# Denominator columns folded into the mLSTM value products, with PSUM banks 2, 3, 4, 5 and 7 reassigned in the chunk step

A Trainium2 kernel in raw Bass, reviewed for correctness before it was run.

## The reference

~~~python
import math
import jax, jax.numpy as jnp
from jax import lax
import numpy as np
D_MODEL = 1024
BATCH = 1
SEQ = 1024
DEPTH = 1
M_HEADS = 4
M_QK_DIM = 128
M_V_DIM = 256
M_QK = M_HEADS * M_QK_DIM
M_WIDTH = M_HEADS * M_V_DIM
M_CHUNK = 64
CONV_WIDTH = 4
A_HEADS = 8
A_HEAD_DIM = 64
A_V_DIM = 2 * A_HEAD_DIM
A_QK = A_HEADS * 2 * A_HEAD_DIM
A_WIDTH = A_HEADS * A_V_DIM
Q_BLOCK = 128
ROPE_THETA = 500000.0
ROPE_DIMS = A_HEAD_DIM // 4
EPS = 1e-6
SPLIT_SIZES = (2 * M_QK, M_WIDTH, 4 * M_HEADS, M_WIDTH, M_WIDTH, A_QK, A_QK, A_WIDTH, A_WIDTH, 2 * D_MODEL)
IN_COLS = sum(SPLIT_SIZES)
kernel_name = "hybrid_mlstm_diffattn_gated_block"
def _rmsnorm(x, g):
    xf = x.astype(jnp.float32)
    y = xf * lax.rsqrt(jnp.mean(xf * xf, axis=-1, keepdims=True) + EPS)
    return (y * g.astype(jnp.float32)).astype(x.dtype)
def _rope_partial(x):
    S = x.shape[-2]
    half = ROPE_DIMS // 2
    inv = ROPE_THETA ** (-jnp.arange(0, ROPE_DIMS, 2, dtype=jnp.float32) / ROPE_DIMS)
    ang = jnp.arange(S, dtype=jnp.float32)[:, None] * inv[None, :]
    cos, sin = jnp.cos(ang), jnp.sin(ang)
    xf = x.astype(jnp.float32)
    x1, x2, rest = xf[..., :half], xf[..., half:ROPE_DIMS], xf[..., ROPE_DIMS:]
    out = jnp.concatenate([x1 * cos - x2 * sin, x2 * cos + x1 * sin, rest], axis=-1)
    return out.astype(x.dtype)
def _centred_dwconv(x, w, b):
    C = x.shape[-1]
    left = CONV_WIDTH // 2
    y = lax.conv_general_dilated(x, w[:, None, :].astype(x.dtype), window_strides=(1,),
                                 padding=[(left, CONV_WIDTH - 1 - left)],
                                 dimension_numbers=('NWC', 'WIO', 'NWC'), feature_group_count=C)
    return y + b.astype(x.dtype)
def _mlstm_chunkwise(q, k, v, i_pre, log_f):
    N, H, S, dk = q.shape
    dv = v.shape[-1]
    L = M_CHUNK
    nc = S // L
    f32 = jnp.float32
    q = q.astype(f32) * (dk ** -0.5)
    def chunk(t):
        return jnp.moveaxis(t.astype(f32).reshape(t.shape[:2] + (nc, L) + t.shape[3:]), 2, 0)
    qc, kc, vc, ic = chunk(q), chunk(k), chunk(v), chunk(i_pre)
    ac = jnp.cumsum(chunk(log_f), axis=-1)
    causal = jnp.tril(jnp.ones((L, L), dtype=bool))
    def body(carry, xs):
        C, n, m = carry
        qb, kb, vb, ib, ab = xs
        D = ab[..., :, None] - ab[..., None, :] + ib[..., None, :]
        D = jnp.where(causal, D, -jnp.inf)
        inter = ab + m[..., None]
        mj = jnp.maximum(inter, jnp.max(D, axis=-1))
        w_inter = jnp.exp(inter - mj)
        s = jnp.einsum('nhjd,nhsd->nhjs', qb, kb) * jnp.exp(D - mj[..., None])
        num = w_inter[..., None] * jnp.einsum('nhjd,nhde->nhje', qb, C) + jnp.einsum('nhjs,nhse->nhje', s, vb)
        den = w_inter * jnp.einsum('nhjd,nhd->nhj', qb, n) + jnp.sum(s, axis=-1)
        h = num / jnp.maximum(jnp.abs(den), jnp.exp(-mj))[..., None]
        A = ab[..., -1]
        g = A[..., None] - ab + ib
        m_new = jnp.maximum(A + m, jnp.max(g, axis=-1))
        wk = jnp.exp(g - m_new[..., None])
        decay = jnp.exp(A + m - m_new)
        C_new = decay[..., None, None] * C + jnp.einsum('nhs,nhsd,nhse->nhde', wk, kb, vb)
        n_new = decay[..., None] * n + jnp.einsum('nhs,nhsd->nhd', wk, kb)
        return (C_new, n_new, m_new), h
    init = (jnp.zeros((N, H, dk, dv), f32), jnp.zeros((N, H, dk), f32), jnp.zeros((N, H), f32))
    _, hs = lax.scan(body, init, (qc, kc, vc, ic, ac))
    return jnp.moveaxis(hs, 0, 2).reshape(N, H, S, dv)
def _diff_attention(q, k, v, lam):
    B, H, _, S, dh = q.shape
    nb = S // Q_BLOCK
    scale = dh ** -0.5
    qb = jnp.moveaxis(q.reshape(B, H, 2, nb, Q_BLOCK, dh), 3, 0)
    def block(qblk):
        s = jnp.einsum('bhcqd,bhckd->bhcqk', qblk, k).astype(jnp.float32) * scale
        p = jax.nn.softmax(s, axis=-1)
        a = p[:, :, 0] - lam * p[:, :, 1]
        return jnp.einsum('bhqk,bhke->bhqe', a, v.astype(jnp.float32))
    out = lax.map(block, qb)
    return jnp.moveaxis(out, 0, 2).reshape(B, H, S, 2 * dh).astype(v.dtype)
def _layer(x, layer_idx, pre_g, w_in, conv_w, conv_b, gate_b, m_norm_g, lambda_qk, a_norm_g,
           w_branch_m, w_branch_a, b_merge, w_out, post_g):
    B, S, _ = x.shape
    xn = _rmsnorm(x, pre_g)
    proj = xn @ w_in
    cuts = [int(c) for c in np.cumsum(SPLIT_SIZES)[:-1]]
    m_qk, m_v, m_g, m_o, m_z, a_q, a_k, a_v, a_z, g_merge = jnp.split(proj, cuts, axis=-1)
    m_qk = jax.nn.silu(_centred_dwconv(m_qk, conv_w, conv_b))
    mq, mk = jnp.split(m_qk, 2, axis=-1)
    mq = mq.reshape(B, S, M_HEADS, M_QK_DIM).transpose(0, 2, 1, 3)
    mk = mk.reshape(B, S, M_HEADS, M_QK_DIM).transpose(0, 2, 1, 3)
    mv = m_v.reshape(B, S, M_HEADS, M_V_DIM).transpose(0, 2, 1, 3)
    gates = (m_g.reshape(B, S, 4, M_HEADS) + gate_b).astype(jnp.float32).transpose(2, 0, 3, 1)
    i_fw, f_fw, i_bw, f_bw = gates[0], gates[1], gates[2], gates[3]
    q2 = jnp.concatenate([mq, jnp.flip(mq, 2)], axis=0)
    k2 = jnp.concatenate([mk, jnp.flip(mk, 2)], axis=0)
    v2 = jnp.concatenate([mv, jnp.flip(mv, 2)], axis=0)
    i2 = jnp.concatenate([i_fw, jnp.flip(i_bw, -1)], axis=0)
    lf2 = jax.nn.log_sigmoid(jnp.concatenate([f_fw, jnp.flip(f_bw, -1)], axis=0))
    h2 = _mlstm_chunkwise(q2, k2, v2, i2, lf2)
    h = h2[:B] + jnp.flip(h2[B:], 2)
    h = _rmsnorm(h.transpose(0, 2, 1, 3), m_norm_g.reshape(M_HEADS, M_V_DIM)).astype(x.dtype)
    h_a = jax.nn.sigmoid(m_o) * h.reshape(B, S, M_WIDTH) * jax.nn.silu(m_z)
    aq = _rope_partial(a_q.reshape(B, S, A_HEADS, 2, A_HEAD_DIM).transpose(0, 2, 3, 1, 4))
    ak = _rope_partial(a_k.reshape(B, S, A_HEADS, 2, A_HEAD_DIM).transpose(0, 2, 3, 1, 4))
    av = a_v.reshape(B, S, A_HEADS, A_V_DIM).transpose(0, 2, 1, 3)
    lam_init = 0.8 - 0.6 * math.exp(-0.3 * layer_idx)
    lq = lambda_qk.astype(jnp.float32)
    lam = jnp.exp(jnp.sum(lq[0] * lq[1])) - jnp.exp(jnp.sum(lq[2] * lq[3])) + lam_init
    o = _diff_attention(aq, ak, av, lam)
    o = _rmsnorm(o, a_norm_g).astype(jnp.float32) * (1.0 - lam_init)
    o = o.astype(x.dtype).transpose(0, 2, 1, 3).reshape(B, S, A_WIDTH)
    h_b = o * jax.nn.silu(a_z)
    g = jax.nn.sigmoid(g_merge + b_merge)
    g_a, g_b = jnp.split(g, 2, axis=-1)
    y = g_a * (h_a @ w_branch_m) + g_b * (h_b @ w_branch_a)
    out = y @ w_out
    return x + _rmsnorm(out, post_g)
def setup_inputs(seed: int = 0) -> dict:
    key = jax.random.key(seed)
    ks = jax.random.split(key, 16)
    f32 = jnp.float32
    nrm = lambda k, shp, s: (jax.random.normal(k, shp, f32) * s)
    x = nrm(ks[0], (BATCH, SEQ, D_MODEL), 1.0)
    pre_norm_g = 1.0 + nrm(ks[1], (DEPTH, D_MODEL), 0.02)
    w_in = nrm(ks[2], (DEPTH, D_MODEL, IN_COLS), D_MODEL ** -0.5)
    conv_w = nrm(ks[3], (DEPTH, CONV_WIDTH, 2 * M_QK), CONV_WIDTH ** -0.5)
    conv_b = nrm(ks[4], (DEPTH, 2 * M_QK), 0.02)
    f_base = jnp.linspace(3.0, 6.0, M_HEADS, dtype=f32)
    zero = jnp.zeros((M_HEADS,), f32)
    gate_base = jnp.stack([zero, f_base, zero, f_base])[None]
    gate_b = gate_base + nrm(ks[5], (DEPTH, 4, M_HEADS), 0.1)
    m_norm_g = 1.0 + nrm(ks[6], (DEPTH, M_WIDTH), 0.02)
    lambda_qk = nrm(ks[7], (DEPTH, 4, A_HEAD_DIM), 0.1)
    a_norm_g = 1.0 + nrm(ks[8], (DEPTH, A_V_DIM), 0.02)
    w_branch_m = nrm(ks[9], (DEPTH, M_WIDTH, D_MODEL), M_WIDTH ** -0.5)
    w_branch_a = nrm(ks[10], (DEPTH, A_WIDTH, D_MODEL), A_WIDTH ** -0.5)
    b_merge = nrm(ks[11], (DEPTH, 2 * D_MODEL), 0.02)
    w_out = nrm(ks[12], (DEPTH, D_MODEL, D_MODEL), D_MODEL ** -0.5)
    post_norm_g = 1.0 + nrm(ks[13], (DEPTH, D_MODEL), 0.02)
    return {"x": x, "pre_norm_g": pre_norm_g, "w_in": w_in, "conv_w": conv_w, "conv_b": conv_b,
            "gate_b": gate_b, "m_norm_g": m_norm_g, "lambda_qk": lambda_qk, "a_norm_g": a_norm_g,
            "w_branch_m": w_branch_m, "w_branch_a": w_branch_a, "b_merge": b_merge, "w_out": w_out,
            "post_norm_g": post_norm_g}
def reference(x, pre_norm_g, w_in, conv_w, conv_b, gate_b, m_norm_g, lambda_qk, a_norm_g,
              w_branch_m, w_branch_a, b_merge, w_out, post_norm_g):
    for l in range(DEPTH):
        x = _layer(x, l, pre_norm_g[l], w_in[l], conv_w[l], conv_b[l], gate_b[l], m_norm_g[l],
                   lambda_qk[l], a_norm_g[l], w_branch_m[l], w_branch_a[l], b_merge[l], w_out[l],
                   post_norm_g[l])
    return x
_drawn_inputs = setup_inputs
def setup_inputs(seed=0):
    import zlib
    import numpy as np
    out = dict(_drawn_inputs(seed))
    spreads = {}
    factors = {'conv_b': 7.969, 'm_norm_g': 7.125, 'a_norm_g': 4.69, 'b_merge': 8.0, 'post_norm_g': 3.88}
    for name, (base, spread) in spreads.items():
        noise = np.random.default_rng([zlib.crc32(name.encode()), seed]).standard_normal(out[name].shape)
        drawn = base * np.exp(spread * noise) if base else spread * noise
        out[name] = __import__('jax').numpy.asarray(drawn.astype(out[name].dtype))
    for name, factor in factors.items():
        out[name] = (out[name] * factor).astype(out[name].dtype)
    return out
~~~

## The kernel before

This version passed the check below.

Parts that the change does not touch are left out, as marked.

~~~python
import math
from contextlib import ExitStack
import numpy as np
import concourse.bass as bass
from concourse import mybir
P = 128
D = 1024
S = 1024
KT = D // P
ST = S // P
HALF = 512
MH, MQK, MV = 4, 128, 256
NC = S // P
AH, AD, AV = 8, 64, 128
CONV = 4
THETA, ROPE = 500000.0, AD // 4
EPS = 1e-6
LAM_INIT = 0.8 - 0.6 * math.exp(-0.3 * 0)
MASKED = -1e30
SPLITS = (2 * MH * MQK, MH * MV, 4 * MH, MH * MV, MH * MV, 2 * AH * AD, 2 * AH * AD, AH * AV, AH * AV, 2 * D)
C_MQK, C_MV, C_MG, C_MO, C_MZ, C_AQ, C_AK, C_AV, C_AZ, C_GM, IN_COLS = (
    int(c) for c in np.cumsum((0,) + SPLITS))
G_M = 8
G_A = G_M + 8 * MH
G_GL = G_A + 4 * (AH - 1)
G_G = G_GL + 4
G_FA = G_G + 8
G_FB = G_FA + KT
G_O = G_FB + KT
G_END = G_O + KT
F32 = mybir.dt.float32
F32R = mybir.dt.float32r
ALU = mybir.AluOpType
ACT = mybir.ActivationFunctionType
AX_X = mybir.AxisListType.X
PASSES = ((0, 0), (0, 1), (1, 0))
K_ID, K_REV, K_MASK, K_COS, K_SIN = 0, P, 2 * P, 4 * P, 4 * P + S
K_END = 4 * P + 2 * S
Q_M, Q_B, Q_WINTER, Q_EMJ, Q_WK = range(5)
ROWS = 32 + MH
V_CW, V_CB, V_MG = 0, CONV * 2 * MH, (CONV + 1) * 2 * MH
V_BM, V_AG, V_PG = V_MG + KT, V_MG + 3 * KT, V_MG + 3 * KT + 1
V_ROWS = V_PG + KT
PREP_DVE = ("wg_zero", "wg_hi", "wg_lo", "ident_r", "mask_r", "vecs", "conv0", "again", "bmerge", "post_g", "pick",
# ... lines 45 to 47 left out
PREP_ACT = ("lam_exp", "exp_f", "ln_f", "decay", "w_inter", "emj", "w_k")
N_SMALL = 14
# ... lines 50 to 57 left out
V_ROUND = (0, 3)
# ... lines 59 to 63 left out
def hybrid_block(nc, x, pre_norm_g, w_in, conv_w, conv_b, gate_b, m_norm_g, lambda_qk, a_norm_g,
                 w_branch_m, w_branch_a, b_merge, w_out, post_norm_g, consts, out):
    ctx = ExitStack()
    with ctx:
        def sb(name, shape, dt=F32, at=ctx):
            return at.enter_context(nc.sbuf_tensor(name, shape, dt))
        def sem(name):
            return ctx.enter_context(nc.semaphore(name))
        def signal(name, per_head=1, base=0):
            return Signal(sem(name), per_head, base)
        spill_m = nc.dram_tensor("spill_m", [2, KT, P, S], F32, kind="Internal").ap()
        spill_a = nc.dram_tensor("spill_a", [2, KT, P, S], F32, kind="Internal").ap()
        spill_g = nc.dram_tensor("spill_g", [2 * KT, P, S], F32, kind="Internal").ap()
# ... lines 77 to 133 left out
        lamt = sb("lamt", [P, 2, AD], at=p_scope)
        lams = sb("lams", [P, 4], at=p_scope)
        masks_f = sb("masks_f", [P, 2, P], at=p_scope)
        vrows = sb("vector_rows", [V_ROWS, P], at=p_scope)
        p_scope.close()
        m_scope = ExitStack()
        qT = sb("q_split", [P, 2, S], F32R, at=m_scope)
        kT = sb("k_split", [P, 2, S], F32R, at=m_scope)
        kseq = sb("k_seq", [P, NC, P], at=m_scope)
        vS = sb("v_split", [P, 2, NC, MV], F32R, at=m_scope)
        ab = sb("sigmoid_work", [P, 2, S], at=m_scope)
        zg = sb("gate_z", [P, 2, S], at=m_scope)
        hacc = sb("h_sum", [P, NC, MV], at=m_scope)
        wt = sb("w_exp", [P, 2, P], at=m_scope)
        ptf = sb("pt_f32", [P, 2, P], at=m_scope)
        pt = sb("pt_split", [P, 2, 2, P], F32R, at=m_scope)
        kw = sb("kw_split", [P, 2, 2, P], F32R, at=m_scope)
        num = sb("num", [P, 2, MV], at=m_scope)
        cf = sb("state_f32", [P, 2, MV + 2], at=m_scope)
        cs = sb("state_split", [P, 2, 2, MV + 2], F32R, at=m_scope)
        dg = sb("diag", [P, 2, P], at=m_scope)
        dsm = sb("den", [P, 4, 2], at=m_scope)
        hc = sb("head_cols", [P, 16, 5], at=m_scope)
        hd = sb("head_decay", [P, 16], at=m_scope)
        hg = sb("head_gain", [P, 2], at=m_scope)
        hstat = sb("h_stat", [P, 2, NC], at=m_scope)
        hst = sb("hT_f32", [P, HALF], at=m_scope)
        hsp0 = sb("hT_split", [P, 2, HALF], F32R, at=m_scope)
        hsp = [hsp0[:], ab[:, 1].rearrange("p (i s) -> p i s", i=2).bitcast(F32R)]
        m_scope.close()
        a_scope = ExitStack()
# ... lines 165 to 195 left out
        ps = ctx.enter_context(nc.psum_tensor("ps", [P, 8, HALF], F32))
# ... lines 197 to 227 left out
        pthi_done = signal("pthi_done", 8)
        ptlo_done = signal("ptlo_done", 8)
        kwhi_done = signal("kwhi_done", 7)
        kwlo_done = signal("kwlo_done", 7)
        inter_done = signal("inter_done", 7)
        intra_done = signal("intra_done", 8)
        upd_done = signal("upd_done", 7)
        intersc_done = signal("intersc_done", 7)
        num_done = signal("num_done", 8)
        den_chain = signal("den_chain", 40)
        h_done = signal("h_done", 8)
        state_done = signal("state_done", 7)
        chi_done = signal("chi_done", 7)
        clo_done = signal("clo_done", 7)
        gate_dve = signal("gate_dve", 12)
        gate_act = signal("gate_act", 10)
        conv_dve = signal("conv_dve", 14)
        conv_act = signal("conv_act", 6)
        qk_hi = signal("qk_hi", 2)
# ... lines 247 to 294 left out
        def _(sp):
            def load_weights(base, per_head, h, j, src, col0):
                assert per_head % 2 == 0
                g, b = tile_no(base, per_head, h, j)
                if not (isinstance(g, int) and g < 2):
                    sp.wait_ge(w_split, 2 * g - 2)
                    if not isinstance(g, int):
                        sp.sem_inc(step_begun, 1)
                sp.dma_start(raw[b][:], src[:, :, bass.ds(col0, P)]).then_inc(raw_loaded[b], 16)
            for t in range(4):
                sp.dma_start(xin[t], x_v[t]).then_inc(x_loaded[t], 16)
# ... lines 306 to 323 left out
            for dst, src in small:
                sp.dma_start(dst, src, allow_slow_non_contiguous=True).then_inc(small_loaded, 16)
            assert len(small) == N_SMALL
            for j in range(2):
# ... lines 328 to 431 left out
        def _(pool):
# ... lines 433 to 442 left out
            def rope(hh, n):
                for half in range(2):
# ... lines 445 to 450 left out
                    pool.wait_ge(rope_done, 3 * turn + 2)
                    pool.tensor_tensor(own, own, other, ALU.add).then_inc(rope_done, 1)
            def with_rope(base, per_head, h, j, hh):
                split_weights(base, per_head, h, j)
# ... lines 455 to 475 left out
        def _(pe):
            def proj_half(base, per_head, h, j, half, moving=xs, amid=None):
                g, b = tile_no(base, per_head, h, j)
                if half == 0:
# ... lines 480 to 489 left out
                mm.then_inc(proj_done, 1)
            def product(dst, st, mv, start=True, stop=True):
                for n, (a, b) in enumerate(PASSES):
                    mm = pe.matmul(dst, st(a), mv(b), start=(start and n == 0), stop=(stop and n == 2))
                return mm
            def product_exact(dst, st, mv_one):
                for a in range(2):
                    mm = pe.matmul(dst, st(a), mv_one, start=(a == 0), stop=(a == 1))
# ... lines 498 to 540 left out
            def tr_round(h, k, srcs, first=False):
                bank = (7, 2)[k % 2]
                if not first:
                    pe.wait_ge(tr_read.sem, tr_read.after(h, k) - 2)
                for q, src in enumerate(srcs):
                    mm = pe.transpose(ps[:, bank, q * P:(q + 1) * P], src, ident[:])
# ... lines 547 to 558 left out
            def m_scores(h, t):
                if t == 0:
                    pe.wait_ge(qk_lo.sem, qk_lo.after(h, 1))
                    pe.wait_ge(tr_read.sem, tr_read.after(h - 1, 9))
                for r in range(2):
                    c = chunk(r, t)
                    sl = slice(c * P, (c + 1) * P)
                    product(ps[:, 2, r * P:(r + 1) * P], lambda a: kT[:, a, sl], lambda b: qT[:, b, sl])
                pe.wait_ge(diag_done.sem, diag_done.after(h, t))
                if t > 0:
                    pe.wait_ge(w_done.sem, w_done.after(h, t - 1))
                pe.matmul(ps[:, 3, 0:2 * P], ident_r[:], mask_r[:].rearrange("p r j -> p (r j)"),
                          start=True, stop=False)
                pe.matmul(ps[:, 3, 0:2 * P], ones[:], dg[:].rearrange("p r j -> p (r j)"),
                          start=False, stop=True).then_inc(score_done.sem, 1)
            def m_products(h, t):
                if t > 0:
                    pe.wait_ge(clo_done.sem, clo_done.after(h, t - 1))
                    pe.wait_ge(den_chain.sem, den_chain.after(h, 5 * t - 4))
                    for r in range(2):
                        c = chunk(r, t)
                        sl = slice(c * P, (c + 1) * P)
                        product(ps[:, 5, r * MV:(r + 1) * MV], lambda a: qT[:, a, sl], lambda b: cs[:, b, r, 0:MV])
                        mm = product(ps[:, 7, 4 + 2 * r:6 + 2 * r], lambda a: qT[:, a, sl],
                                     lambda b: cs[:, b, r, MV:MV + 2])
                    mm.then_inc(inter_done.sem, 1)
                    pe.wait_ge(num_done.sem, num_done.after(h, t - 1))
                pe.wait_ge(ptlo_done.sem, ptlo_done.after(h, t))
                if t == 0:
                    pe.wait_ge(tr_read.sem, tr_read.after(h - 1, 9))
                for r in range(2):
                    c = chunk(r, t)
                    product(ps[:, 4, r * MV:(r + 1) * MV], lambda a: pt[:, a, r, :], lambda b: vS[:, b, c, :])
                    mm = product_exact(ps[:, 7, 2 * r:2 * r + 2], lambda a: pt[:, a, r, :], ones_r[:])
                mm.then_inc(intra_done.sem, 1)
                if t < NC - 1:
                    pe.wait_ge(kwlo_done.sem, kwlo_done.after(h, t))
                    if t > 0:
                        pe.wait_ge(state_done.sem, state_done.after(h, t - 1))
                    for r in range(2):
                        c = chunk(r, t)
                        product(ps[:, 6, r * MV:(r + 1) * MV], lambda a: kw[:, a, r, :], lambda b: vS[:, b, c, :])
                        mm = product_exact(ps[:, 7, 8 + 2 * r:10 + 2 * r], lambda a: kw[:, a, r, :], ones_r[:])
                    mm.then_inc(upd_done.sem, 1)
            def h_rounds(h, e):
                for i in range(2):
                    tr_round(h, 2 * e + i, [hacc[:, c, e * P:(e + 1) * P] for c in range(4 * i, 4 * i + 4)],
                             first=(e == 0))
            def m_head(h, last):
                proj_half(G_M, 8, h, 0, 0, amid=lambda: v_rounds(h - 1, 1))
                m_scores(h, 0)
                for t in range(NC):
                    proj_half(G_M, 8, h, (t + 1) // 2, (t + 1) % 2)
                    m_products(h, t)
                    if t < NC - 1:
                        m_scores(h, t + 1)
                proj_half(G_M, 8, h, 4, 1)
                proj_half(G_M, 8, h, 5, 0)
                pe.wait_ge(den_chain.sem, den_chain.after(h, 5 * (NC - 1) + 1))
                pe.wait_ge(hs_done.sem, hs_done.after(h))
                h_rounds(h, 0)
                proj_half(G_M, 8, h, 5, 1)
                h_rounds(h, 1)
                for half in range(2):
                    proj_half(G_M, 8, h, 6, half)
                proj_half(G_M, 8, h, 7, 0, amid=None if last else lambda: v_rounds(h, 0))
                proj_half(G_M, 8, h, 7, 1, amid=None if last else lambda: k_rounds(h))
            pe.wait_ge(prep_dve, prep_dve_at("col_bw"))
# ... lines 627 to 665 left out
            def squares(h, n):
                pe.wait_ge(a_osq.sem, a_osq.after(h, n))
                pe.matmul(ps[:, 7, 2 * P:4 * P], ones[:], osq[:], start=True, stop=True).then_inc(a_ss.sem, 1)
            def a_head(h, first, last):
                def filler(n, amid=None):
                    if not last:
                        proj_half(G_A, 4, h, n // 2, n % 2, amid=amid)
# ... lines 673 to 751 left out
        def _(dve):
# ... lines 753 to 757 left out
            dve.memset(eps[:], EPS).then_inc(consts_set, 1)
            dve.memset(ones[:], 1.0).then_inc(consts_set, 1)
            dve.memset(rawa[:], 0.0).then_inc(consts_set, 1)
            dve.memset(r_reset[:], 1.0).then_inc(consts_set, 1)
# ... lines 762 to 765 left out
            dve.wait_ge(consts_set, 4)
            dve.tensor_copy(ones_r[:], ones[:, 0:2]).then_inc(consts_set, 1)
            starts = r_reset[:].rearrange("m (c j) -> m c j", j=P)[:, :, 0]
            dve.memset(starts, 0.0).then_inc(consts_set, 1)
# ... lines 770 to 831 left out
            def conv_taps(hn, j):
# ... lines 833 to 838 left out
                dve.tensor_scalar(y, src[:, 0:S], hcv[:, j, 0:1], hcv[:, j, CONV:CONV + 1],
                                  ALU.mult, ALU.add).then_inc(conv_dve.sem, 1)
                for w in range(1, CONV):
                    dve.wait_ge(conv_dve.sem, conv_dve.after(hn, n + w - 1))
                    dve.scalar_tensor_tensor(y, src[:, w:w + S], hcv[:, j, w:w + 1], y,
                                             ALU.mult, ALU.add).then_inc(conv_dve.sem, 1)
                dve.wait_ge(conv_dve.sem, conv_dve.after(hn, n + CONV - 1))
                dve.scalar_tensor_tensor(qkf[:, j], y, -1.0, y, ALU.mult, ALU.min).then_inc(conv_dve.sem, 1)
# ... lines 847 to 858 left out
            def v_low(hn, e):
                for i in range(2):
                    dve.wait_ge(tr_hi.sem, tr_hi.after(hn, 2 * e + i))
                    dve.tensor_tensor(vS[:, 1, 4 * i:4 * i + 4, e * P:(e + 1) * P],
                                      ps[:, (7, 2)[i], :].rearrange("p (c d) -> p c d", c=4),
                                      vS[:, 0, 4 * i:4 * i + 4, e * P:(e + 1) * P].bitcast(F32),
                                      ALU.subtract).then_inc(tr_read.sem, 1)
            gate_rows(r_i, 0, ("i_fw", "i_bw"))
            gate_rows(r_f, 1, ("f_fw", "f_bw"))
# ... lines 868 to 901 left out
            mark(dve.tensor_copy(col[:, 0:NC], cols_ps[:, :, :, 0:MH]), "col_fw")
            mark(dve.tensor_copy(colrev[:], cols_ps[:, :, :, 32:ROWS]), "col_rev")
            mark(dve.tensor_copy(decay[:], ps[:, 7, 256:256 + 16 * MH].rearrange("p (m c) -> p m c", m=MH)), "decay_all")
            dve.wait_ge(prep_pe, 5)
            mark(dve.tensor_copy(col[:, NC:2 * NC], ps[:, 7, 0:NC * 5 * MH].rearrange(
                "p (c q m) -> p c q m", c=NC, q=5)), "col_bw")
            after_step("col_bw")
            conv_logsig(0, 1)
            v_low(0, 0)
            conv_final(0, 1)
            qk_low(0, 0)
            qk_low(0, 1)
            v_low(0, 1)
            def gate_abs(h, e, part):
                g, _ = tile_no(G_M, 8, h, 2 * e + part)
                dve.wait_ge(proj_read, 2 * g + 2)
                src = rawb[:] if part == 0 else zg[:, e]
                if part == 1 and e == 0:
                    dve.wait_ge(spilled_m[1], 16 * (2 * h + 1))
                if part == 0 and e == 1:
                    dve.wait_ge(gate_dve.sem, gate_dve.after(h, 5))
                dve.scalar_tensor_tensor(ab[:, part], src, -1.0, src, ALU.mult, ALU.min).then_inc(gate_dve.sem, 1)
            def gate_logsig(h, e, part):
                n = 6 * e + 2 * part
# ... lines 926 to 929 left out
                if part == 1:
                    dve.wait_ge(gate_dve.sem, gate_dve.after(h, n + 1))
                    dve.tensor_tensor(ab[:, 1], ab[:, 0], ab[:, 1], ALU.add).then_inc(gate_dve.sem, 1)
            def gate_final(h, e):
                dve.wait_ge(gate_act.sem, gate_act.after(h, 5 * e + 4))
# ... lines 935 to 946 left out
            def m_step(h, t):
                if t < NC - 1:
                    diagonals(h, t + 1)
                dve.wait_ge(w_done.sem, w_done.after(h, t))
                if t > 0:
                    dve.wait_ge(ptlo_done.sem, ptlo_done.after(h, t - 1))
                dve.tensor_tensor(ptf[:], ps[:, 2, 0:2 * P].rearrange("p (r j) -> p r j", r=2), wt[:],
                                  ALU.mult).then_inc(ptf_done.sem, 1)
                dve.wait_ge(pthi_done.sem, pthi_done.after(h, t))
                dve.tensor_tensor(pt[:, 1], ptf[:], pt[:, 0].bitcast(F32), ALU.subtract).then_inc(ptlo_done.sem, 1)
                if t < NC - 1:
                    dve.wait_ge(kwhi_done.sem, kwhi_done.after(h, t))
# ... lines 959 to 968 left out
                elif t == 4:
                    gate_abs(h, 0, 1)
                elif t == 5:
                    gate_logsig(h, 0, 1)
                elif t == 6:
                    gate_final(h, 0)
                    gate_abs(h, 1, 0)
                elif t == 7:
                    gate_logsig(h, 1, 0)
                dve.wait_ge(intra_done.sem, intra_done.after(h, t))
                intra = ps[:, 4, :].rearrange("p (r e) -> p r e", r=2)
                if t > 0:
                    dve.wait_ge(intersc_done.sem, intersc_done.after(h, t - 1))
                    dve.tensor_tensor(num[:], intra, num[:], ALU.add).then_inc(num_done.sem, 1)
                else:
                    dve.tensor_copy(num[:], intra).then_inc(num_done.sem, 1)
                if t < NC - 1:
                    dve.wait_ge(upd_done.sem, upd_done.after(h, t))
                    upd = ps[:, 6, :].rearrange("p (r e) -> p r e", r=2)
                    nup = ps[:, 7, 8:12].rearrange("p (r two) -> p r two", r=2)
                    if t == 0:
                        dve.tensor_copy(cf[:, :, 0:MV], upd)
                        d = dve.tensor_copy(cf[:, :, MV:MV + 2], nup)
                    else:
                        dve.wait_ge(clo_done.sem, clo_done.after(h, t - 1))
                        for r in range(2):
                            dve.scalar_tensor_tensor(cf[:, r, 0:MV], cf[:, r, 0:MV], hd[:, 8 * r + t:8 * r + t + 1],
                                                     upd[:, r], ALU.mult, ALU.add)
                            d = dve.scalar_tensor_tensor(cf[:, r, MV:MV + 2], cf[:, r, MV:MV + 2],
                                                         hd[:, 8 * r + t:8 * r + t + 1], nup[:, r], ALU.mult, ALU.add)
                    d.then_inc(state_done.sem, 1)
                dve.tensor_copy(dsm[:, 0], ps[:, 7, 0:4].rearrange("p (r two) -> p r two", two=2)[:, :, 0]) \
                    .then_inc(den_chain.sem, 1)
                dve.wait_ge(den_chain.sem, den_chain.after(h, 5 * t))
                if t > 0:
                    for r in range(2):
                        d = dve.scalar_tensor_tensor(dsm[:, 1, r:r + 1], ps[:, 7, 4 + 2 * r:5 + 2 * r],
                                                     hc[:, 8 * r + t, Q_WINTER:Q_WINTER + 1], dsm[:, 0, r:r + 1],
                                                     ALU.mult, ALU.add)
                    d.then_inc(den_chain.sem, 1)
                else:
                    dve.tensor_copy(dsm[:, 1], dsm[:, 0]).then_inc(den_chain.sem, 1)
                dve.wait_ge(den_chain.sem, den_chain.after(h, 5 * t + 1))
                dve.tensor_scalar(dsm[:, 0], dsm[:, 1], -1.0, None, ALU.mult).then_inc(den_chain.sem, 1)
                dve.wait_ge(den_chain.sem, den_chain.after(h, 5 * t + 2))
                for r in range(2):
                    d = dve.scalar_tensor_tensor(dsm[:, 2, r:r + 1], dsm[:, 1, r:r + 1],
                                                 hc[:, 8 * r + t, Q_EMJ:Q_EMJ + 1], dsm[:, 0, r:r + 1],
                                                 ALU.max, ALU.max)
                d.then_inc(den_chain.sem, 1)
                dve.wait_ge(den_chain.sem, den_chain.after(h, 5 * t + 3))
                dve.reciprocal(dsm[:, 3], dsm[:, 2]).then_inc(den_chain.sem, 1)
                if t < NC - 1:
                    dve.wait_ge(chi_done.sem, chi_done.after(h, t))
                    dve.tensor_tensor(cs[:, 1], cf[:], cs[:, 0].bitcast(F32), ALU.subtract).then_inc(clo_done.sem, 1)
                dve.wait_ge(den_chain.sem, den_chain.after(h, 5 * t + 4))
                dve.wait_ge(num_done.sem, num_done.after(h, t))
                if t > 0:
                    dve.wait_ge(h_done.sem, h_done.after(h, t - 1))
                for r in range(2):
                    c = chunk(r, t)
                    if t < NC // 2:
                        d = dve.tensor_scalar(hacc[:, c], num[:, r], dsm[:, 3, r:r + 1], None, ALU.mult)
                    else:
                        d = dve.scalar_tensor_tensor(hacc[:, c], num[:, r], dsm[:, 3, r:r + 1], hacc[:, c],
                                                     ALU.mult, ALU.add)
                d.then_inc(h_done.sem, 1)
            def h_out(h, e):
                for k in (2 * e, 2 * e + 1):
                    i = k % 2
                    dve.wait_ge(tr_done.sem, tr_done.after(h, k))
                    if k > 0:
                        dve.wait_ge(hsplit_done.sem, hsplit_done.after(h, k - 1))
                    dve.tensor_tensor(hst[:], ps[:, (7, 2)[k % 2], :], zg[:, e, i * HALF:(i + 1) * HALF],
                                      ALU.mult).then_inc(tr_read.sem, 1)
                    dve.wait_ge(hsp_hi.sem, hsp_hi.after(h, k))
                    dve.tensor_tensor(hsp[i][:, 1], hst[:], hsp[i][:, 0].bitcast(F32), ALU.subtract) \
# ... lines 1046 to 1109 left out
            def mix(h, q):
                b = q % 2
                dve.wait_ge(a_exp.sem, a_exp.after(h, 2 * q + 1))
                dve.reciprocal(rden[:, 0], den[:, b]).then_inc(a_mix.sem, 1)
                dve.wait_ge(a_mix.sem, a_mix.after(h, 4 * q))
                dve.tensor_scalar(rden[:, 1, 0:1], rden[:, 0, 1:2], neglam[:], None, ALU.mult).then_inc(a_mix.sem, 1)
                if q >= 2:
                    dve.wait_ge(a_tr.sem, a_tr.after(h, round_of(q - 2, 1)))
                dve.tensor_scalar(am[b][:], pr[:, 0], rden[:, 0, 0:1], None, ALU.mult).then_inc(a_mix.sem, 1)
                dve.wait_ge(a_mix.sem, a_mix.after(h, 4 * q + 2))
                dve.scalar_tensor_tensor(am[b][:], pr[:, 1], rden[:, 1, 0:1], am[b][:], ALU.mult,
                                         ALU.add).then_inc(a_mix.sem, 1)
            def maxima(h, q):
                for c in range(2):
# ... lines 1124 to 1193 left out
            def merge(n, base):
                with dve.Fori(0, KT // 2) as c:
                    for par in range(2):
# ... lines 1197 to 1209 left out
                        else:
                            dve.tensor_tensor(fw[:], fw[:], fb[:], ALU.mult).then_inc(f_product, 1)
                            dve.wait_ge(f_product, i + 2)
                            dve.tensor_tensor(yd, yd, fw[:], ALU.add).then_inc(f_y, 1)
                            dve.wait_ge(y_hi, 2 * c + par + 1)
                            dve.tensor_tensor(ys[:, 1, bass.ds(2 * c + par, 1), :].rearrange("p one s -> p (one s)"), yd,
# ... lines 1216 to 1232 left out
            for t in range(ST):
                dve.scalar_tensor_tensor(orow[:, t], orow[:, t], tail_stat[:, t:t + 1], xres[:, t],
                                         ALU.mult, ALU.add).then_inc(o_out, 1)
        @block.scalar
        def _(act):
            def mark(ins, name):
                assert name in PREP_ACT
                ins.then_inc(prep_act, 1)
            def read_half(base, per_head, h, j, half, dst, scale=1.0, bias=None):
                g, _ = tile_no(base, per_head, h, j)
                act.wait_ge(proj_done, 2 * g + half + 1)
                if bias is None:
                    act.activation(dst, ps[:, half, :], ACT.Copy, scale=scale).then_inc(proj_read, 1)
                else:
                    act.activation(dst, ps[:, half, :], ACT.Identity, bias=bias).then_inc(proj_read, 1)
            def exp_ln(t, sig, waits_own):
                act.activation(t, t, ACT.Exp).then_inc(sig, 1)
                act.wait_ge(sig, waits_own)
                act.activation(t, t, ACT.Ln, bias=1.0).then_inc(sig, 1)
# ... lines 1252 to 1255 left out
            def x_high(t):
                for i in range(2):
                    act.wait_ge(x_tr, 2 * t + i + 1)
                    act.activation(xs[:, 0, 4 * i:4 * i + 4, t * P:(t + 1) * P],
                                   ps[:, 2 + 2 * (t % 2) + i, :].rearrange("p (k s) -> p k s", k=4),
                                   ACT.Copy).then_inc(x_hi, 1)
            act.wait_ge(consts_set, 1)
            for t in range(ST):
# ... lines 1264 to 1268 left out
                act.wait_ge(x_stat, 3 * t + 2)
                act.activation(xstat[:, 1, t:t + 1], xstat[:, 1, t:t + 1], ACT.Exp, scale=-0.5).then_inc(x_stat, 1)
                if t > 0:
                    x_high(t - 1)
# ... lines 1273 to 1276 left out
            def conv_exp(hn, j):
                act.wait_ge(conv_dve.sem, conv_dve.after(hn, 10 + 2 * j))
                act.activation(qkf[:, j], qkf[:, j], ACT.Exp).then_inc(conv_act.sem, 1)
            def qk_high(hn, j):
                act.wait_ge(conv_dve.sem, conv_dve.after(hn, 11 + 2 * j))
                act.activation((qT, kT)[j][:, 0], qkf[:, j], ACT.Copy).then_inc(qk_hi.sem, 1)
            def read_conv(base, per_head, h, hn, j, tile):
                for half in range(2):
# ... lines 1285 to 1288 left out
            def k_rows(h):
                for i in range(2):
                    act.wait_ge(tr_done.sem, tr_done.after(h, 6 + i))
                    act.activation(kseq[:, 4 * i:4 * i + 4], ps[:, (7, 2)[i], :].rearrange("p (c d) -> p c d", c=4),
                                   ACT.Copy).then_inc(tr_read.sem, 1)
            def v_high(h, e):
                for i in range(2):
                    act.wait_ge(tr_done.sem, tr_done.after(h, 4 + 4 * e + i))
                    act.activation(vS[:, 0, 4 * i:4 * i + 4, e * P:(e + 1) * P],
                                   ps[:, (7, 2)[i], :].rearrange("p (c d) -> p c d", c=4),
                                   ACT.Copy).then_inc(tr_hi.sem, 1)
            def read_gate(base, per_head, h, j, half, n, buf, bias):
                if half == 0 and not (isinstance(n, int) and n < 2):
# ... lines 1302 to 1356 left out
            def gate_exp(h, e):
                act.wait_ge(gate_dve.sem, gate_dve.after(h, 6 * e + 4))
                act.activation(ab[:, 1], ab[:, 1], ACT.Exp).then_inc(gate_act.sem, 1)
            def read_oz(h, n):
                j, half = divmod(n, 2)
# ... lines 1362 to 1368 left out
                else:
                    read_rope(G_M, 8, h, 0, 2 * j, half)
            def m_step(h, t, last):
                act.wait_ge(score_done.sem, score_done.after(h, t))
                if t == 0:
                    act.wait_ge(hcols.sem, hcols.after(h, 0))
                else:
                    act.wait_ge(ptf_done.sem, ptf_done.after(h, t - 1))
                for r in range(2):
                    a = act.activation(wt[:, r], ps[:, 3, r * P:(r + 1) * P], ACT.Exp,
                                       bias=hc[:, 8 * r + t, Q_B:Q_B + 1])
                a.then_inc(w_done.sem, 1)
                act.wait_ge(ptf_done.sem, ptf_done.after(h, t))
                if t > 0:
                    act.wait_ge(intra_done.sem, intra_done.after(h, t - 1))
                act.activation(pt[:, 0], ptf[:], ACT.Copy).then_inc(pthi_done.sem, 1)
                if t < NC - 1:
                    if t > 0:
                        act.wait_ge(upd_done.sem, upd_done.after(h, t - 1))
                    else:
                        act.wait_ge(tr_read.sem, tr_read.after(h - 1, 7))
                    for r in range(2):
                        a = act.activation(kw[:, 0, r], kseq[:, chunk(r, t)], ACT.Copy,
# ... lines 1392 to 1400 left out
                    gate_exp_ln(h, 1, 0)
                if t < NC - 1:
                    read_oz(h, t + 1)
                else:
                    read_qk(h, 0, 0, last)
                if t > 0:
                    act.wait_ge(inter_done.sem, inter_done.after(h, t - 1))
                    act.wait_ge(h_done.sem, h_done.after(h, t - 1))
                    for r in range(2):
                        a = act.activation(num[:, r], ps[:, 5, r * MV:(r + 1) * MV], ACT.Copy,
                                           scale=hc[:, 8 * r + t, Q_WINTER:Q_WINTER + 1])
                    a.then_inc(intersc_done.sem, 1)
                if t < NC - 1:
                    act.wait_ge(state_done.sem, state_done.after(h, t))
                    act.activation(cs[:, 0], cf[:], ACT.Copy).then_inc(chi_done.sem, 1)
            own = (slice(0, AD), slice(AD, P))
            def k_high(hh):
                act.wait_ge(rope_done, 3 * (4 * hh + 3) + 3)
                for c in range(2):
                    act.activation(ks[own[c], c, 0], qkf[own[c], 1], ACT.Copy).then_inc(a_qk_hi.sem, 1)
            def q_high(hh, comps=(0, 1)):
                for c in comps:
                    act.activation(qs[own[c], c], qkf[own[c], 0], ACT.Copy).then_inc(a_qk_hi.sem, 1)
            def read_rope(base, per_head, h, hh, n, half):
                if half == 0 and not is_zero(hh):
# ... lines 1426 to 1428 left out
            def m_head(h, last):
# ... lines 1430 to 1438 left out
                act.wait_ge(hs_act.sem, hs_act.after(h, 0))
                act.activation(hstat[:, 1], hstat[:, 0], ACT.Ln, bias=eps[:], scale=1.0 / MV).then_inc(hs_act.sem, 1)
                act.wait_ge(hs_act.sem, hs_act.after(h, 1))
                act.activation(hstat[:, 1], hstat[:, 1], ACT.Exp, scale=-0.5).then_inc(hs_act.sem, 1)
                gate_exp_ln(h, 1, 1)
                read_qk(h, 0, 1, last)
                gate_exp(h, 1)
                read_qk(h, 1, 0, last)
                for e in range(2):
                    for k in (2 * e, 2 * e + 1):
                        i = k % 2
                        act.wait_ge(tr_read.sem, tr_read.after(h, k))
                        act.wait_ge(spilled_m[i], 16 * (2 * h + (e + 1)))
                        act.activation(hsp[i][:, 0], hst[:], ACT.Copy).then_inc(hsp_hi.sem, 1)
                        act.wait_ge(hsplit_done.sem, hsplit_done.after(h, k))
                        act.dma_start(spill_m[:, bass.ds(2 * h + e, 1), :, i * HALF:(i + 1) * HALF].rearrange(
# ... lines 1455 to 1483 left out
            def exps(h, q, comps=(0, 1)):
# ... lines 1485 to 1487 left out
                for c in comps:
                    act.wait_ge(a_max.sem, a_max.after(h, 2 * q + c))
                    act.activation(pr[:, c], ps[:, 2 + 2 * c:4 + 2 * c, :].rearrange("p b k -> p (b k)"), ACT.Exp,
                                   bias=nmax[:, b, c:c + 1], accum_out=den[:, b, c:c + 1]).then_inc(a_exp.sem, 1)
            def high_round(h, k, dst):
                act.wait_ge(a_tr.sem, a_tr.after(h, k))
                act.activation(dst, ps[:, 6, :].rearrange("p (k s) -> p k s", k=4), ACT.Copy).then_inc(a_tr_hi.sem, 1)
            def at_dst(q, i):
                return at_s[:, 0, 4 * i:4 * i + 4, (q % 2) * P:(q % 2 + 1) * P]
            def o_read(h, n):
                act.wait_ge(a_pv.sem, a_pv.after(h, n))
                if n > 0:
                    act.wait_ge(a_ost.sem, a_ost.after(h, 2 * (n - 1)))
                act.activation(of[:], ps[:, 7, 0:2 * P], ACT.Copy).then_inc(a_of.sem, 1)
            def o_rstd(h, n):
                act.wait_ge(a_ss.sem, a_ss.after(h, n))
# ... lines 1504 to 1506 left out
                act.wait_ge(a_rs.sem, a_rs.after(h, 2 * n))
                act.activation(ors[:], ors[:], ACT.Exp, scale=-0.5).then_inc(a_rs.sem, 1)
            def o_high(h, n):
                act.wait_ge(a_ost.sem, a_ost.after(h, 2 * n + 1))
                act.wait_ge(spilled_a, 16 * (4 * h + (n + 1)))
                act.activation(osp[:, 0], ost[:], ACT.Copy).then_inc(a_ohi.sem, 1)
            def a_head(h, first, last):
                def read_filler(n):
# ... lines 1515 to 1535 left out
                for q in range(ST):
# ... lines 1537 to 1559 left out
                    if q == 1:
                        act.wait_ge(a_gate_dve.sem, a_gate_dve.after(h, 1))
                        act.activation(aw[:], aw[:], ACT.Exp).then_inc(a_gate_act.sem, 1)
                    if q in (2, 4):
                        o_high(h, q // 2 - 1)
# ... lines 1565 to 1624 left out
_INS = ["x", "pre_norm_g", "w_in", "conv_w", "conv_b", "gate_b", "m_norm_g", "lambda_qk", "a_norm_g",
# ... lines 1626 to 1643 left out
def kernel(**inputs):
# ... lines 1645 to 1649 left out
    args = [nc.dram_tensor(n, a.shape, mybir.dt.from_np(a.dtype), kind="ExternalInput").ap()
            for n, a in arrays.items()]
    out = nc.dram_tensor("out", (1, S, D), F32, kind="ExternalOutput").ap()
# ... lines 1653 to 1656 left out
~~~

## The change

The change removes the separate two-column matmuls that produced the mLSTM denominator. The value operand `vS` gains two columns that hold one (zero in its low part), so the intra product yields numerator and denominator together, and the inter product takes all `MV + 2` state columns at once. Each direction's product then needs a bank of its own, so the exponent matrix moves into the upper half of bank 2, which frees bank 3, and bank 7 takes the second intra product. The DVE denominator chain shrinks from five signals a step to three.

~~~diff
--- before.py
+++ after.py
@@ -139,21 +139,21 @@
         m_scope = ExitStack()
         qT = sb("q_split", [P, 2, S], F32R, at=m_scope)
         kT = sb("k_split", [P, 2, S], F32R, at=m_scope)
         kseq = sb("k_seq", [P, NC, P], at=m_scope)
-        vS = sb("v_split", [P, 2, NC, MV], F32R, at=m_scope)
+        vS = sb("v_split", [P, 2, NC, MV + 2], F32R, at=m_scope)
         ab = sb("sigmoid_work", [P, 2, S], at=m_scope)
         zg = sb("gate_z", [P, 2, S], at=m_scope)
         hacc = sb("h_sum", [P, NC, MV], at=m_scope)
         wt = sb("w_exp", [P, 2, P], at=m_scope)
         ptf = sb("pt_f32", [P, 2, P], at=m_scope)
         pt = sb("pt_split", [P, 2, 2, P], F32R, at=m_scope)
         kw = sb("kw_split", [P, 2, 2, P], F32R, at=m_scope)
-        num = sb("num", [P, 2, MV], at=m_scope)
+        num = sb("num", [P, 2, MV + 2], at=m_scope)
         cf = sb("state_f32", [P, 2, MV + 2], at=m_scope)
         cs = sb("state_split", [P, 2, 2, MV + 2], F32R, at=m_scope)
         dg = sb("diag", [P, 2, P], at=m_scope)
-        dsm = sb("den", [P, 4, 2], at=m_scope)
+        dsm = sb("den", [P, 3, 2], at=m_scope)
         hc = sb("head_cols", [P, 16, 5], at=m_scope)
         hd = sb("head_decay", [P, 16], at=m_scope)
         hg = sb("head_gain", [P, 2], at=m_scope)
         hstat = sb("h_stat", [P, 2, NC], at=m_scope)
@@ -233,9 +233,9 @@
         intra_done = signal("intra_done", 8)
         upd_done = signal("upd_done", 7)
         intersc_done = signal("intersc_done", 7)
         num_done = signal("num_done", 8)
-        den_chain = signal("den_chain", 40)
+        den_chain = signal("den_chain", 24)
         h_done = signal("h_done", 8)
         state_done = signal("state_done", 7)
         chi_done = signal("chi_done", 7)
         clo_done = signal("clo_done", 7)
@@ -564,42 +564,35 @@
                     c = chunk(r, t)
                     sl = slice(c * P, (c + 1) * P)
                     product(ps[:, 2, r * P:(r + 1) * P], lambda a: kT[:, a, sl], lambda b: qT[:, b, sl])
                 pe.wait_ge(diag_done.sem, diag_done.after(h, t))
-                if t > 0:
-                    pe.wait_ge(w_done.sem, w_done.after(h, t - 1))
-                pe.matmul(ps[:, 3, 0:2 * P], ident_r[:], mask_r[:].rearrange("p r j -> p (r j)"),
+                pe.matmul(ps[:, 2, 2 * P:4 * P], ident_r[:], mask_r[:].rearrange("p r j -> p (r j)"),
                           start=True, stop=False)
-                pe.matmul(ps[:, 3, 0:2 * P], ones[:], dg[:].rearrange("p r j -> p (r j)"),
+                pe.matmul(ps[:, 2, 2 * P:4 * P], ones[:], dg[:].rearrange("p r j -> p (r j)"),
                           start=False, stop=True).then_inc(score_done.sem, 1)
             def m_products(h, t):
                 if t > 0:
                     pe.wait_ge(clo_done.sem, clo_done.after(h, t - 1))
-                    pe.wait_ge(den_chain.sem, den_chain.after(h, 5 * t - 4))
+                    pe.wait_ge(num_done.sem, num_done.after(h, t - 1))
                     for r in range(2):
                         c = chunk(r, t)
                         sl = slice(c * P, (c + 1) * P)
-                        product(ps[:, 5, r * MV:(r + 1) * MV], lambda a: qT[:, a, sl], lambda b: cs[:, b, r, 0:MV])
-                        mm = product(ps[:, 7, 4 + 2 * r:6 + 2 * r], lambda a: qT[:, a, sl],
-                                     lambda b: cs[:, b, r, MV:MV + 2])
+                        mm = product(ps[:, (5, 3)[r], 0:MV + 2], lambda a: qT[:, a, sl], lambda b: cs[:, b, r, :])
                     mm.then_inc(inter_done.sem, 1)
-                    pe.wait_ge(num_done.sem, num_done.after(h, t - 1))
                 pe.wait_ge(ptlo_done.sem, ptlo_done.after(h, t))
-                if t == 0:
-                    pe.wait_ge(tr_read.sem, tr_read.after(h - 1, 9))
                 for r in range(2):
                     c = chunk(r, t)
-                    product(ps[:, 4, r * MV:(r + 1) * MV], lambda a: pt[:, a, r, :], lambda b: vS[:, b, c, :])
-                    mm = product_exact(ps[:, 7, 2 * r:2 * r + 2], lambda a: pt[:, a, r, :], ones_r[:])
+                    mm = product(ps[:, (4, 7)[r], 0:MV + 2], lambda a: pt[:, a, r, :], lambda b: vS[:, b, c, :])
                 mm.then_inc(intra_done.sem, 1)
                 if t < NC - 1:
                     pe.wait_ge(kwlo_done.sem, kwlo_done.after(h, t))
                     if t > 0:
                         pe.wait_ge(state_done.sem, state_done.after(h, t - 1))
                     for r in range(2):
                         c = chunk(r, t)
-                        product(ps[:, 6, r * MV:(r + 1) * MV], lambda a: kw[:, a, r, :], lambda b: vS[:, b, c, :])
-                        mm = product_exact(ps[:, 7, 8 + 2 * r:10 + 2 * r], lambda a: kw[:, a, r, :], ones_r[:])
+                        product(ps[:, 6, r * MV:(r + 1) * MV], lambda a: kw[:, a, r, :], lambda b: vS[:, b, c, 0:MV])
+                        at = MV + 4 + 2 * r
+                        mm = product_exact(ps[:, 7, at:at + 2], lambda a: kw[:, a, r, :], ones_r[:])
                     mm.then_inc(upd_done.sem, 1)
             def h_rounds(h, e):
                 for i in range(2):
                     tr_round(h, 2 * e + i, [hacc[:, c, e * P:(e + 1) * P] for c in range(4 * i, 4 * i + 4)],
@@ -613,9 +606,9 @@
                     if t < NC - 1:
                         m_scores(h, t + 1)
                 proj_half(G_M, 8, h, 4, 1)
                 proj_half(G_M, 8, h, 5, 0)
-                pe.wait_ge(den_chain.sem, den_chain.after(h, 5 * (NC - 1) + 1))
+                pe.wait_ge(num_done.sem, num_done.after(h, NC - 1))
                 pe.wait_ge(hs_done.sem, hs_done.after(h))
                 h_rounds(h, 0)
                 proj_half(G_M, 8, h, 5, 1)
                 h_rounds(h, 1)
@@ -907,8 +900,11 @@
                 "p (c q m) -> p c q m", c=NC, q=5)), "col_bw")
             after_step("col_bw")
             conv_logsig(0, 1)
             v_low(0, 0)
+            ones_cols = ones[:, 0:2 * NC].rearrange("p (c two) -> p c two", two=2)
+            dve.tensor_copy(vS[:, 0, :, MV:MV + 2], ones_cols)
+            dve.tensor_scalar(vS[:, 1, :, MV:MV + 2], ones_cols, 0.0, None, ALU.mult)
             conv_final(0, 1)
             qk_low(0, 0)
             qk_low(0, 1)
             v_low(0, 1)
@@ -974,19 +970,21 @@
                     gate_final(h, 0)
                     gate_abs(h, 1, 0)
                 elif t == 7:
                     gate_logsig(h, 1, 0)
-                dve.wait_ge(intra_done.sem, intra_done.after(h, t))
-                intra = ps[:, 4, :].rearrange("p (r e) -> p r e", r=2)
                 if t > 0:
                     dve.wait_ge(intersc_done.sem, intersc_done.after(h, t - 1))
-                    dve.tensor_tensor(num[:], intra, num[:], ALU.add).then_inc(num_done.sem, 1)
-                else:
-                    dve.tensor_copy(num[:], intra).then_inc(num_done.sem, 1)
+                def add_intra(r):
+                    src = ps[:, (4, 7)[r], 0:MV + 2]
+                    if t > 0:
+                        return dve.tensor_tensor(num[:, r], src, num[:, r], ALU.add)
+                    return dve.tensor_copy(num[:, r], src)
+                dve.wait_ge(intra_done.sem, intra_done.after(h, t))
+                add_intra(0)
                 if t < NC - 1:
                     dve.wait_ge(upd_done.sem, upd_done.after(h, t))
                     upd = ps[:, 6, :].rearrange("p (r e) -> p r e", r=2)
-                    nup = ps[:, 7, 8:12].rearrange("p (r two) -> p r two", r=2)
+                    nup = ps[:, 7, MV + 4:MV + 8].rearrange("p (r two) -> p r two", r=2)
                     if t == 0:
                         dve.tensor_copy(cf[:, :, 0:MV], upd)
                         d = dve.tensor_copy(cf[:, :, MV:MV + 2], nup)
                     else:
@@ -996,42 +994,31 @@
                                                      upd[:, r], ALU.mult, ALU.add)
                             d = dve.scalar_tensor_tensor(cf[:, r, MV:MV + 2], cf[:, r, MV:MV + 2],
                                                          hd[:, 8 * r + t:8 * r + t + 1], nup[:, r], ALU.mult, ALU.add)
                     d.then_inc(state_done.sem, 1)
-                dve.tensor_copy(dsm[:, 0], ps[:, 7, 0:4].rearrange("p (r two) -> p r two", two=2)[:, :, 0]) \
-                    .then_inc(den_chain.sem, 1)
-                dve.wait_ge(den_chain.sem, den_chain.after(h, 5 * t))
-                if t > 0:
-                    for r in range(2):
-                        d = dve.scalar_tensor_tensor(dsm[:, 1, r:r + 1], ps[:, 7, 4 + 2 * r:5 + 2 * r],
-                                                     hc[:, 8 * r + t, Q_WINTER:Q_WINTER + 1], dsm[:, 0, r:r + 1],
-                                                     ALU.mult, ALU.add)
-                    d.then_inc(den_chain.sem, 1)
-                else:
-                    dve.tensor_copy(dsm[:, 1], dsm[:, 0]).then_inc(den_chain.sem, 1)
-                dve.wait_ge(den_chain.sem, den_chain.after(h, 5 * t + 1))
-                dve.tensor_scalar(dsm[:, 0], dsm[:, 1], -1.0, None, ALU.mult).then_inc(den_chain.sem, 1)
-                dve.wait_ge(den_chain.sem, den_chain.after(h, 5 * t + 2))
+                add_intra(1).then_inc(num_done.sem, 1)
+                dve.wait_ge(num_done.sem, num_done.after(h, t))
+                dve.tensor_scalar(dsm[:, 0], num[:, :, MV], -1.0, None, ALU.mult).then_inc(den_chain.sem, 1)
+                dve.wait_ge(den_chain.sem, den_chain.after(h, 3 * t))
                 for r in range(2):
-                    d = dve.scalar_tensor_tensor(dsm[:, 2, r:r + 1], dsm[:, 1, r:r + 1],
+                    d = dve.scalar_tensor_tensor(dsm[:, 1, r:r + 1], num[:, r, MV:MV + 1],
                                                  hc[:, 8 * r + t, Q_EMJ:Q_EMJ + 1], dsm[:, 0, r:r + 1],
                                                  ALU.max, ALU.max)
                 d.then_inc(den_chain.sem, 1)
-                dve.wait_ge(den_chain.sem, den_chain.after(h, 5 * t + 3))
-                dve.reciprocal(dsm[:, 3], dsm[:, 2]).then_inc(den_chain.sem, 1)
+                dve.wait_ge(den_chain.sem, den_chain.after(h, 3 * t + 1))
+                dve.reciprocal(dsm[:, 2], dsm[:, 1]).then_inc(den_chain.sem, 1)
                 if t < NC - 1:
                     dve.wait_ge(chi_done.sem, chi_done.after(h, t))
                     dve.tensor_tensor(cs[:, 1], cf[:], cs[:, 0].bitcast(F32), ALU.subtract).then_inc(clo_done.sem, 1)
-                dve.wait_ge(den_chain.sem, den_chain.after(h, 5 * t + 4))
-                dve.wait_ge(num_done.sem, num_done.after(h, t))
+                dve.wait_ge(den_chain.sem, den_chain.after(h, 3 * t + 2))
                 if t > 0:
                     dve.wait_ge(h_done.sem, h_done.after(h, t - 1))
                 for r in range(2):
                     c = chunk(r, t)
                     if t < NC // 2:
-                        d = dve.tensor_scalar(hacc[:, c], num[:, r], dsm[:, 3, r:r + 1], None, ALU.mult)
+                        d = dve.tensor_scalar(hacc[:, c], num[:, r, 0:MV], dsm[:, 2, r:r + 1], None, ALU.mult)
                     else:
-                        d = dve.scalar_tensor_tensor(hacc[:, c], num[:, r], dsm[:, 3, r:r + 1], hacc[:, c],
+                        d = dve.scalar_tensor_tensor(hacc[:, c], num[:, r, 0:MV], dsm[:, 2, r:r + 1], hacc[:, c],
                                                      ALU.mult, ALU.add)
                 d.then_inc(h_done.sem, 1)
             def h_out(h, e):
                 for k in (2 * e, 2 * e + 1):
@@ -1374,9 +1361,9 @@
                     act.wait_ge(hcols.sem, hcols.after(h, 0))
                 else:
                     act.wait_ge(ptf_done.sem, ptf_done.after(h, t - 1))
                 for r in range(2):
-                    a = act.activation(wt[:, r], ps[:, 3, r * P:(r + 1) * P], ACT.Exp,
+                    a = act.activation(wt[:, r], ps[:, 2, (2 + r) * P:(3 + r) * P], ACT.Exp,
                                        bias=hc[:, 8 * r + t, Q_B:Q_B + 1])
                 a.then_inc(w_done.sem, 1)
                 act.wait_ge(ptf_done.sem, ptf_done.after(h, t))
                 if t > 0:
@@ -1406,9 +1393,9 @@
                 if t > 0:
                     act.wait_ge(inter_done.sem, inter_done.after(h, t - 1))
                     act.wait_ge(h_done.sem, h_done.after(h, t - 1))
                     for r in range(2):
-                        a = act.activation(num[:, r], ps[:, 5, r * MV:(r + 1) * MV], ACT.Copy,
+                        a = act.activation(num[:, r], ps[:, (5, 3)[r], 0:MV + 2], ACT.Copy,
                                            scale=hc[:, 8 * r + t, Q_WINTER:Q_WINTER + 1])
                     a.then_inc(intersc_done.sem, 1)
                 if t < NC - 1:
                     act.wait_ge(state_done.sem, state_done.after(h, t))
~~~

## The check

The check is the build for the chip, then a run in the instruction-level simulator with its race detector on. The run must end, and the outputs must be finite and agree with the reference within bounds. The ways it can end:

A. it passes
B. a data race: two accesses to the same memory (SBUF, PSUM or DRAM) that nothing orders, a PSUM bank conflict among them
C. a semaphore race: a wait that different increments can meet, or an increment or clear that is not ordered with a wait and can change what the wait sees
D. deadlock or hang: instructions wait on each other for ever, whether the build finds the cycle, the simulator stops, or the run times out
E. NaN or inf turns up in an output or on the way
F. wrong values: finite, but they differ from the reference by more than the check allows
G. a read of memory that was never written or still holds another tile's data, or an access out of bounds
H. the build refuses the kernel: no space, an operand or instruction that the hardware rules do not allow, or a check of the builder such as low-precision accumulation
I. the chip stops the program with an error

## The review, before the run

**Bank 2 (scores in 0:256, exponents in 256:512).** This sharing is new, and the PE wait on `w_done` is gone.
- Within a step, PE writes the scores and then the exponents, and signals `score_done`. ACT reads the upper half and signals `w_done`. DVE reads the lower half only after `w_done`, so ACT and DVE never read the bank together.
- PE returns to bank 2 in `m_scores(h, t + 1)`, which follows `m_products(h, t)` and its wait on `ptlo_done.after(h, t)`. That signal comes after `ptf_done(t)`, and so after `w_done(t)`. The dropped wait is implied.
- The PSUM page of the Trainium skill says a starting matmul clears written bits over the whole bank but leaves the data. The score groups are closed before the mask group starts, and the mask/diagonal pair runs back to back. No open sum is lost.

**Banks 5 and 3 (inter).** PE writes columns 0:258 after `num_done.after(h, t - 1)`. DVE issues that signal after the previous `intersc_done`, which is ACT's read of both banks. Bank 3's old exponent role is gone, and its first write is now at t = 1.

**Banks 4 and 7 (intra), and 7 again for the state normaliser.**
- PE writes intra r=1 into 7[0:258], signals `intra_done`, then writes 7[260:264] and signals `upd_done`.
- DVE reads only bank 4 in `add_intra(0)`. It touches bank 7 after `upd_done`, first for `nup` and then for `add_intra(1)`. At t = 7 there is no update, so `intra_done` is enough.
- The next write to bank 7 follows `num_done(t)`, which `add_intra(1)` signals last.
- At t = 0 the removed wait on `tr_read.after(h - 1, 9)` still stands in `m_scores(h, 0)`, earlier in PE order.
- Before `h_rounds` reuses banks 7 and 2, PE waits on `num_done.after(h, NC - 1)`. It has already passed `ptlo_done(7)`.

**Counts.** `den_chain` has three increments a step, 3 × 8 = 24 a head, with waits at indices 3t, 3t+1 and 3t+2. `num_done` stays at 8. Every `den_chain` wait in view was converted.

**Deadlock.** `num_done(t)` now comes after `upd_done(t)`. That needs `kwlo_done(t)` and `state_done(t-1)`, both earlier in DVE order. ACT's inter scaling at step t needs `inter_done` and `h_done(t-1)`, both fed by step t-1. No cycle.

**`num` and `dsm`.** ACT rewrites `num` only after `h_done(t-1)`, and DVE's reads of column `MV` precede that signal. `dsm` rows 0 to 2 are each rewritten after their reader: rows 0 and 1 through the chain, row 2 through `h_done` → `intersc_done`.

**Ones columns.** Both planes and all eight chunks are filled once. `v_high` and `v_low` write only columns 0:256, so the fill survives every head. The two fills carry no increment, but PE's first read waits on `ptlo_done(0,0)`, which DVE signals later in order. `ones[:, 0:2 * NC]` is 16 columns viewed as 8 × 2, matching the destination. Outputs are written as F32R, as with `ones_r`.

**Numerics.** Over the three passes the extra columns give hi·1 + hi·0 + lo·1, the same row sum as `product_exact`. ACT scales the inter denominator by the same `Q_WINTER` column. Columns 256 and 257 are both written, so no 258-column read touches unset PSUM. Widths and offsets stay even (258, 260, 262), and 258 fp32 fit one bank.

**Least trusted place.** SBUF aliasing deserves the least trust. `vS` grows by 128 bytes and `num` by 16, so later `m_scope` tensors shift against the scopes sharing that memory. On the prep side, the fills follow `after_step("col_bw")` and `v_low(0, 0)`, whose `tr_hi` wait runs back through ACT to PE. Neighbouring bytes were already written under that order. On the attention side, dead `vS` only pushes the live tensors higher. The `a_scope` list is not in view, so a small chance of overlap or lack of space remains.

A 86%, B 5%, C 1%, D 2%, E 1%, F 2%, G 1%, H 2%, I 0%

Forecast: A

## The result

The version passed the check.

## Which parts matter

Each of these was run through the same check:

- the change without its part at lines 581 to 617 (from `product(ps[:, 5, r * MV:(r + 1) * MV], lambda a: qT[:, a, sl], lambda `) of the kernel before: was refused by the build ("AssertionError: matmul output free dimension mismatch: expected 258 (rhs free dimension), but got 256 /   line 628, in _: m_head(h, False) /   line 610, in m_head: m_products(h, t)")
- the change without its part at lines 1000 to 1025 (from `dve.tensor_copy(dsm[:, 0], ps[:, 7, 0:4].rearrange("p (r two) -> p r t`) of the kernel before: was refused by the build ("IndexError: index 3 for dimension 1 is out of range [0, 3) for [128, 3, 2]. Note bass does not support negative indexing. /   line 744, in hybrid_block: @block.vector /   line 1106, in _: m_head(h, False)")

## Why

The version passed: the build accepted it, and the simulator run with its race detector on met the bounds. The code shows what keeps the riskiest places in order.

**Bank 2 now holds scores and exponents.** The exponents moved to `ps[:, 2, 2 * P:4 * P]`, and PE's wait on `w_done` was removed.
- ACT reads the upper half after `score_done` and signals `w_done`. DVE reads the lower half only after `dve.wait_ge(w_done.sem, w_done.after(h, t))`.
- PE rewrites the bank in `m_scores(h, t + 1)`. That stands after `m_products(h, t)` in PE order, and `m_products(h, t)` holds `pe.wait_ge(ptlo_done.sem, ptlo_done.after(h, t))`.
- DVE signals `ptlo_done` from the subtraction that follows `ptf`, so both reads are over. The removed wait was implied.
- Letting DVE read without its `w_done` wait could have put two engines in one bank (not run).

**Bank 7 holds the second intra product and the normaliser update.** PE writes columns 0:258, signals `intra_done`, and, while `t < NC - 1`, writes columns 260:264 and signals `upd_done`.
- After `intra_done`, DVE runs only `add_intra(0)`, which reads bank 4. Its reads of bank 7, `nup` and `add_intra(1)`, follow `upd_done`. At t = 7 there is no update, so `intra_done` suffices.
- Calling `add_intra(1)` beside `add_intra(0)` would let DVE read bank 7 while PE still writes the update columns (not run).
- The update's starting matmul does not spoil the intra sum. The Trainium skill's page "PSUM — Partial Sum Buffer" says such a matmul clears written bits over the bank and leaves the data, and the intra group is already closed.

**The return to banks 3, 4, 5 and 7.** For t > 0, `pe.wait_ge(num_done.sem, num_done.after(h, t - 1))` stands before the inter products. `num_done` sits on `add_intra(1)`, DVE's last PSUM read of the step, and for t > 0 DVE has by then waited on `intersc_done`, ACT's read of banks 5 and 3. Left on `add_intra(0)`, it would no longer order the write of `num` by `add_intra(1)` before the negation that reads it (not run); PE's return to bank 7 is also held by `clo_done`, which comes later in DVE order. At t = 0, the wait on `tr_read.after(h - 1, 9)` in `m_scores` still covers bank 7.

**Counts.** `den_chain` gets one increment each from the negation, the last `ALU.max` instruction and the reciprocal: 3 × 8 = 24 a head, as declared. The waits use 3t, 3t + 1 and 3t + 2. Had 40 stayed, DVE's waits in the second head would probably ask for values its own earlier increments never reach (not run; the `Signal` class is not printed).

**Values.** The new `vS` columns hold 1 in the high part and 0 in the low. The three passes give hi·1 + hi·0 + lo·1, the row sum the removed `product_exact` gave. ACT scales the inter denominator column by the same `Q_WINTER` factor as the numerators. The per-head writes to `vS` shown cover columns 0:256, so one fill serves all heads.

**The runs with a part left out.** Both were refused by the build. Without the PE part, `vS[:, b, c, :]` is 258 wide against a 256-column output. Without the denominator part, the old code indexes `dsm` at 3 where the size is 3. They show that the parts are tied by shape. They say nothing about any wait, because nothing was simulated.

**Not settled.** No run removes a single wait, so which one is needed rests on reading the code. That the enlarged `vS` and `num` cause no fault with the scopes sharing their memory rests on the pass, since those lines are left out. No timing is shown.

## On a chip

The Trainium skill's page "PSUM — Partial Sum Buffer" says that two engines in one bank and quadrant at once raise an error and can give wrong data. As far as the printed lines show, the semaphore waits read above keep the engines apart in the banks traced, but no chip run is shown. Whether F32R products on the chip round as in the simulator, and whether the step became faster, rest on nothing shown.

## The review in hindsight

The forecast was right. Two steps decided it.

The first was showing that the removed `w_done` wait is implied: "That signal comes after `ptf_done(t)`, and so after `w_done(t)`." It follows the signal back through DVE's order to both readers of bank 2.

The second was the bank 7 trace: "It touches bank 7 after `upd_done`, first for `nup` and then for `add_intra(1)`." This explains why the two `add_intra` calls stand apart, and it covers t = 7, where there is no update.

The `den_chain` count (24 a head) and the row sum of the ones columns were worked with numbers and hold.

The place it trusted least, the shifted SBUF layout, could not be closed fully from the printed lines. The review said so and kept a small chance for it, and the run closed it.

## What to carry to other kernels

When a wait is removed because two results now share a PSUM bank, trace the waits that remain back to every reader of that bank, and check that the last reader's signal comes before the next write. When one bank holds products finished at different times, check that no read of the bank by another engine can overlap any write to it, not just that the late columns are read late. When a chain of signals gets shorter, recount increments per trip against the declared total and every wait index. A build refusal over a shape or an index after leaving out a part shows a tie in shapes, and says nothing about synchronisation.
